# A change to a kernel

A Trainium2 kernel in Tile. Each change is traced through the code before it is run; then its result is given, and at the end why.

## The inputs

From the reference program:

~~~python
D_MODEL = 2048
BATCH = 1
SEQ = 256
DEPTH = 1
DEC_BATCH = 1
DEC_SEQ = 64
PAST_LEN = 256
CHUNK = 64
GMLP_CHUNK = 128
GMLP_WIDTH = D_MODEL
GMLP_GROUPS = 8
GMLP_GROUP_DIM = GMLP_WIDTH // GMLP_GROUPS
N_HEADS = 32
N_KV_HEADS = 4
HEAD_DIM = 64
Q_REP = N_HEADS // N_KV_HEADS
WINDOW = 128
WIN_CHUNKS = WINDOW // CHUNK
ROPE_THETA = 500000.0
ROT_DIM = HEAD_DIM // 4
D_FF = ((8 * D_MODEL // 3 + 255) // 256) * 256
Q_WIDTH = N_HEADS * HEAD_DIM
KV_WIDTH = N_KV_HEADS * HEAD_DIM
IN_COLS = 2 * GMLP_WIDTH + Q_WIDTH + 2 * KV_WIDTH
EPS = 1e-6
NEG = -1e30
kernel_name = "hybrid_gmlp_swa_streaming_step"
_drawn_inputs = setup_inputs
def setup_inputs(seed: int = 0) -> dict:
    key = jax.random.key(seed)
    ks = jax.random.split(key, 24)
    f32 = jnp.float32
    swa_len = min(WINDOW, PAST_LEN)
    def nrm(k, shape, scale):
        return jax.random.normal(k, shape, f32) * scale
    return {
        "x_prompt": nrm(ks[0], (BATCH, SEQ, D_MODEL), 1.0),
        "x_sample": nrm(ks[1], (DEC_BATCH, DEC_SEQ, D_MODEL), 1.0),
        "cache_swa_k": nrm(ks[2], (DEPTH, DEC_BATCH, swa_len, N_KV_HEADS, HEAD_DIM), 1.0),
        "cache_swa_v": nrm(ks[3], (DEPTH, DEC_BATCH, swa_len, N_KV_HEADS, HEAD_DIM), 1.0),
        "norm_mix_g": 1.0 + nrm(ks[4], (DEPTH, D_MODEL), 0.02),
        "w_in": nrm(ks[5], (DEPTH, D_MODEL, IN_COLS), D_MODEL ** -0.5),
        "gmlp_ln_g": 1.0 + nrm(ks[6], (DEPTH, GMLP_WIDTH), 0.02),
        "gmlp_ln_b": nrm(ks[7], (DEPTH, GMLP_WIDTH), 0.02),
        "gmlp_ws": nrm(ks[8], (DEPTH, GMLP_GROUPS, GMLP_CHUNK, GMLP_CHUNK), GMLP_CHUNK ** -0.5),
        "gmlp_bs": 1.0 + nrm(ks[9], (DEPTH, GMLP_GROUPS, GMLP_CHUNK), 0.1),
        "attn_sinks": nrm(ks[10], (DEPTH, N_HEADS), 0.5),
        "w_gate": nrm(ks[11], (DEPTH, D_MODEL, 2 * D_MODEL), D_MODEL ** -0.5),
        "b_gate": nrm(ks[12], (DEPTH, 2 * D_MODEL), 0.02),
        "w_branch_a": nrm(ks[13], (DEPTH, GMLP_WIDTH, D_MODEL), GMLP_WIDTH ** -0.5),
        "w_branch_b": nrm(ks[14], (DEPTH, Q_WIDTH, D_MODEL), Q_WIDTH ** -0.5),
        "w_out": nrm(ks[15], (DEPTH, D_MODEL, D_MODEL), D_MODEL ** -0.5),
        "norm_ffn_g": 1.0 + nrm(ks[16], (DEPTH, D_MODEL), 0.02),
        "w_ffn_gate": nrm(ks[17], (DEPTH, D_MODEL, D_FF), D_MODEL ** -0.5),
        "w_ffn_up": nrm(ks[18], (DEPTH, D_MODEL, D_FF), D_MODEL ** -0.5),
        "w_ffn_down": nrm(ks[19], (DEPTH, D_FF, D_MODEL), D_FF ** -0.5),
        "final_norm_g": 1.0 + nrm(ks[20], (D_MODEL,), 0.02),
    }
def setup_inputs(seed=0):
    import zlib
    import numpy as np
    out = dict(_drawn_inputs(seed))
    spreads = {}
    factors = {'gmlp_ln_g': 7.773,
     'gmlp_ln_b': 7.885,
     'attn_sinks': 31.527,
     'b_gate': 8.0,
     'norm_ffn_g': 4.225,
     'final_norm_g': 23.583}
    for name, (base, spread) in spreads.items():
        noise = np.random.default_rng([zlib.crc32(name.encode()), seed]).standard_normal(out[name].shape)
        drawn = base * np.exp(spread * noise) if base else spread * noise
        out[name] = __import__('jax').numpy.asarray(drawn.astype(out[name].dtype))
    for name, factor in factors.items():
        out[name] = (out[name] * factor).astype(out[name].dtype)
    return out
~~~

## The kernel

This version passes the check below.

~~~python
from contextlib import ExitStack
import numpy as np
import concourse.bass as bass
import concourse.tile as tile
from concourse import mybir
from concourse.masks import make_identity
from concourse._compat import with_exitstack
F32 = mybir.dt.float32
F32R = mybir.dt.float32r
AF = mybir.ActivationFunctionType
ALU = mybir.AluOpType
AX = mybir.AxisListType
PSUM = bass.MemoryType.PSUM
DRAM = bass.MemoryType.DRAM
P = 128
D = 2048
DC = D // P
T = 320
TS = 64
F = 5632
FC = F // P
W = 512
EPS = 1e-6
NPOS = 128 + T
WARM = 8
RAWS = 4
PARTS = 3
FPARTS = (16, 16, 12)
DOWN = [
    [(0, 4), (512, 4), (1024, 4), (1536, 4)],
    [(0, 4), (512, 4), (1024, 4), (1536, 2), (1792, 2)],
]
QV = [("q", 0), ("q", 1), ("v", 0), ("q", 2), ("v", 1), ("q", 3), ("v", 2), ("v", 3)]
QK0 = [14, 24, 18, 12]
NK = [64, 128, 192, 192, 192]
KC = [0, 0, 0, 64, 256]
VB = [[(6, 64)], [(0, 128)], [(0, 128), (2, 64)], [(1, 128), (3, 64)], [(4, 128), (5, 64)]]
def f32(ap):
    return ap.bitcast(F32)
def products(a):
    w_in, w_gate = a["w_in"][0], a["w_gate"][0]
    w_fg, w_fu, w_fd = a["w_ffn_gate"][0], a["w_ffn_up"][0], a["w_ffn_down"][0]
    out = [(w_in, 3 * D)]
    for c, g in QV:
        out.append((w_in, (2 if c == "q" else 1) * D + g * W))
    for w, c0 in (
        (w_gate, D), (a["w_branch_b"][0], 0), (w_in, 0), (w_gate, 0), (a["w_branch_a"][0], 0), (a["w_out"][0], 0)
    ):
        out += [(w, c0 + g * W) for g in range(4)]
    out = [(w, c0, 0, DC, 4) for w, c0 in out]
    f0 = 0
    for nf in FPARTS:
        for g in range(nf // 4):
            out += [(w, f0 * P + g * W, 0, DC, 4) for w in (w_fg, w_fu)]
        out += [(w_fd, c0, f0, nf, nt) for c0, nt in DOWN[f0 + nf == FC]]
        f0 += nf
    return out
@with_exitstack
def tile_hybrid_step(ctx: ExitStack, tc: tile.TileContext, a: dict, outs: list):
    nc = tc.nc
    y_p, y_s, ko_p, vo_p, ko_s, vo_s, gv_s = outs
    w_in, w_gate = a["w_in"][0], a["w_gate"][0]
    w_ba, w_bb, w_out = a["w_branch_a"][0], a["w_branch_b"][0], a["w_out"][0]
    w_fg, w_fu, w_fd = a["w_ffn_gate"][0], a["w_ffn_up"][0], a["w_ffn_down"][0]
    main = ctx.enter_context(tc.tile_pool(name="main", bufs=1))
    wpool = ctx.enter_context(tc.tile_pool(name="wpool", bufs=1))
    tmp = ctx.enter_context(tc.tile_pool(name="tmp", bufs=2))
    psum = ctx.enter_context(tc.tile_pool(name="psum", bufs=8, space=PSUM))
    dram = ctx.enter_context(tc.tile_pool(name="dram", bufs=1, space=DRAM))
    def bank(name):
        return psum.tile([P, 512], F32, tag="bank", name=name)
    now = [0]
    calendar = {}
    def later(slots, fn):
        calendar.setdefault(now[0] + max(1, slots), []).append(fn)
    startup = tc.manual_schedule()
    startup.__enter__()
    def pump():
        now[0] += 1
        for fn in calendar.pop(now[0], []):
            fn()
    def flush():
        while calendar:
            pump()
    def split(hi, lo, src, eng=None):
        if eng is None:
            nc.scalar.activation(hi, src, AF.Copy)
        else:
            eng.tensor_copy(hi, src)
        nc.vector.tensor_tensor(lo, src, f32(hi), op=ALU.subtract)
    plan = []
    for w, c0, k0, nk, nt in products(a):
        plan += [(w, c0, k0 + kb, nt) for kb in range(0, nk, 2)]
    raws, parts = {}, {}
    at_block = [0]
    def fetch(j):
        if j < len(plan):
            w, c0, k, nt = plan[j]
            raws[j] = wpool.tile([P, 2, W], F32, tag="raw", name=f"raw_{j}", bufs=RAWS)
            nc.sync.dma_start(
                raws[j][:, :, : nt * P],
                w[k * P : (k + 2) * P, c0 : c0 + nt * P].rearrange("(c p) m -> p c m", p=P),
            )
    def high(j, eng=None):
        if j < len(plan):
            n = plan[j][3] * P
            hi = wpool.tile([P, 2, W], F32R, tag="hi", name=f"hi_{j}", bufs=PARTS)
            parts[j] = [hi]
            if eng is None:
                nc.scalar.activation(hi[:, :, :n], raws[j][:, :, :n], AF.Copy)
            else:
                eng.tensor_copy(hi[:, :, :n], raws[j][:, :, :n])
    def low(j):
        if j < len(plan):
            n = plan[j][3] * P
            lo = wpool.tile([P, 2, W], F32R, tag="lo", name=f"lo_{j}", bufs=PARTS)
            parts[j].append(lo)
            nc.vector.tensor_tensor(
                lo[:, :, :n], raws.pop(j)[:, :, :n], f32(parts[j][0][:, :, :n]), op=ALU.subtract
            )
    def prepare(j, eng=None):
        high(j, eng)
        low(j)
    def gemm(w, c0, xh, xl, name, k0=0, nk=DC, nt=4):
        ps = [bank(f"mm_{name}_{t}") for t in range(nt)]
        for kb in range(0, nk, 2):
            j = at_block[0]
            at_block[0] += 1
            assert plan[j][1:] == (c0, k0 + kb, nt)
            ahead = j + PARTS - 1
            todo = ahead not in parts
            if todo:
                high(ahead)
            hi, lo = parts.pop(j)
            for t in range(nt):
                cols = slice(t * P, (t + 1) * P)
                for c in range(2):
                    k = kb + c
                    o = ps[t][:, :T]
                    nc.tensor.matmul(o, hi[:, c, cols], xh[:, k, :], start=(k == 0), stop=False)
                    nc.tensor.matmul(o, hi[:, c, cols], xl[:, k, :], start=False, stop=False)
                    nc.tensor.matmul(o, lo[:, c, cols], xh[:, k, :], start=False, stop=(k == nk - 1))
                if t == 1:
                    if todo:
                        low(ahead)
                    fetch(ahead + RAWS)
                if t % 2 == 1:
                    pump()
        return [p[:, :T] for p in ps]
    ident = main.tile([P, P], F32, name="ident")
    make_identity(nc, ident)
    ones = main.tile([P, P], F32, name="ones")
    nc.vector.memset(ones, 1.0)
    eps = main.tile([P, 1], F32, name="eps")
    nc.vector.memset(eps, EPS)
    tok = main.tile([P, 3, D], F32, name="tok")
    nc.gpsimd.memset(tok[TS:P, 2, :], 0.0)
    f1 = main.tile([P, DC, T], F32, name="f1")
    xh = main.tile([P, DC, T], F32R, name="xh")
    xl = main.tile([P, DC, T], F32R, name="xl")
    xs = [(i, P if i < 2 else TS) for i in range(3)]
    vecs = main.tile([96, P], F32, name="vecs")
    vec = main.tile([P, 96], F32, name="vec")
    def load_x(h):
        c = slice(h * W, (h + 1) * W)
        nc.sync.dma_start(tok[:, 0:2, c], a["x_prompt"][0][:, c].rearrange("(t p) d -> p t d", p=P))
        nc.sync.dma_start(tok[0:TS, 2, c], a["x_sample"][0][:, c])
    scrap = main.tile([P, 1], F32, name="scrap")
    nc.scalar.activation(scrap, eps, AF.Sqrt)
    nc.scalar.dma_start(vecs[0:16, :], a["norm_mix_g"][0].rearrange("(c p) -> c p", p=P))
    load_x(0)
    for j in range(RAWS):
        if j in (1, 2, 3):
            load_x(j)
        fetch(j)
    def put_vec(r0, n):
        vt = bank(f"vt_{r0}")
        nc.tensor.transpose(vt[:, 0:n], vecs[r0 : r0 + n, :], ident[r0 : r0 + n, r0 : r0 + n])
        nc.vector.tensor_copy(vec[:, r0 : r0 + n], vt[:, 0:n])
    warm = bank("warm")
    for _ in range(WARM):
        nc.tensor.matmul(warm[:, 0:P], ones, ones, start=True, stop=True)
    put_vec(0, 16)
    def rstd_from(r, var, scale, name):
        n, w = r.shape[0], r.shape[1]
        v = tmp.tile([P, w], F32, tag="e1", name="rv_" + name, bufs=4)[:n]
        t = tmp.tile([P, w], F32, tag="e1", name="rt_" + name, bufs=4)[:n]
        nc.vector.tensor_scalar(v, var, scale, EPS, op0=ALU.mult, op1=ALU.add)
        nc.scalar.activation(r, v, AF.Sqrt)
        nc.vector.reciprocal(r, r)
        nc.vector.tensor_tensor(t, v, r, op=ALU.mult)
        nc.vector.scalar_tensor_tensor(t, t, -0.5, r, ALU.mult, ALU.mult)
        nc.vector.scalar_tensor_tensor(r, t, 1.5, r, ALU.add, ALU.mult)
    ss = main.tile([P, 3, 4], F32, name="ss")
    nc.vector.memset(ss, 0.5)
    rx = main.tile([P, T], F32, name="rx")
    def squares(h, i, n):
        c = slice(h * W, (h + 1) * W)
        x = tok[:n, i, c]
        sq = bank(f"sq_{h}_{i}")[:n]
        if i < 2:
            nc.vector.scalar_tensor_tensor(
                sq, x, 1.0, x, ALU.mult, ALU.mult, accum_out=ss[:n, i, h : h + 1]
            )
        else:
            nc.scalar.activation(sq, x, AF.Square, accum_out=ss[:n, i, h : h + 1])
    rs1 = main.tile([P, 3], F32, name="rs1")
    def x_norm():
        ssum = main.tile([P, 3], F32, name="ssum")
        nc.vector.reduce_sum(ssum, ss, axis=AX.X)
        rstd_from(rs1, ssum, 1.0 / D, "x")
        diag = f1[:, 0:3, 0:P]
        for i, n in xs:
            nc.vector.tensor_scalar_mul(diag[:, i, :], ident, rs1[:, i : i + 1])
        xst["diag"] = diag
    def x_spread():
        rb = bank("rb")
        diag = xst["diag"]
        for i, n in xs:
            nc.tensor.matmul(rb[:, i * P : (i + 1) * P], ones, diag[:, i, :], start=True, stop=True)
        nc.vector.tensor_copy(rx, rb[:, :T])
    def put_rope():
        nc.vector.tensor_tensor(cos_t, cos_t, rx, op=ALU.mult)
        nc.vector.tensor_tensor(sin_t, sin_t, rx, op=ALU.mult)
    xt_d = dram.tile([P, DC, T], F32, name="xt_d")
    xst = {}
    def x_in(k):
        pt = bank(f"xt_{k}")
        for i, n in xs:
            nc.tensor.transpose(pt[:, i * P : (i + 1) * P], tok[:, i, k * P : (k + 1) * P], ident)
        gm = vec[:, k : k + 1]
        nc.scalar.activation(xh[:, k, :], pt[:, :T], AF.Copy, scale=gm)
        nc.vector.scalar_tensor_tensor(
            xl[:, k, :], pt[:, :T], gm, f32(xh[:, k, :]), ALU.mult, ALU.subtract
        )
        xst[k] = pt
    def x_keep(k):
        if k % 4 == 0:
            xst["st"] = tmp.tile([P, 4, T], F32, tag="st", name=f"st_{k}")
        nc.scalar.activation(xst["st"][:, k % 4, :], xst.pop(k)[:, :T], AF.Copy)
        if k % 4 == 3:
            nc.scalar.dma_start(xt_d[:, k - 3 : k + 1, :], xst["st"])
    x_in(0)
    prepare(0, nc.vector)
    x_in(1)
    fetch(RAWS)
    x_keep(0)
    x_in(2)
    prepare(1)
    fetch(RAWS + 1)
    for k in range(3, DC):
        later(k - 2, lambda k=k: x_keep(k - 2))
        later(k - 2, lambda k=k: x_in(k))
    for k in (DC - 2, DC - 1):
        later(k, lambda k=k: x_keep(k))
    for h in range(4):
        for i, n in xs:
            later(4 + 3 * h + i, lambda h=h, i=i, n=n: squares(h, i, n))
    later(16, x_norm)
    later(20, x_spread)
    later(21, put_rope)
    later(7, lambda: nc.scalar.dma_start(vecs[32:48, :], a["norm_ffn_g"][0].rearrange("(c p) -> c p", p=P)))
    later(18, lambda: put_vec(32, 32))
    later(19, lambda: put_vec(64, 32))
    later(7, lambda: nc.scalar.dma_start(vecs[64:96, :], a["b_gate"][0].rearrange("(c p) -> c p", p=P)))
    later(7, lambda: nc.scalar.dma_start(vecs[48:64, :], a["final_norm_g"].rearrange("(c p) -> c p", p=P)))
    attn = tc.tile_pool(name="attn", bufs=1)
    ap = attn.__enter__()
    cos_t = ap.tile([P, T], F32, name="cos_t")
    sin_t = ap.tile([P, T], F32, name="sin_t")
    sink_a = ap.tile([P, 32], F32, name="sink_a")
    ckv = ap.tile([P, 2, 256], F32, tag="qs", name="ckv")
    sink = ap.tile([P, 16], F32, name="sink")
    nsink = ap.tile([P, 16], F32, name="nsink")
    def load_small():
        nc.scalar.dma_start(cos_t, a["rope_c"])
        nc.scalar.dma_start(sin_t, a["rope_s"])
        nc.scalar.dma_start(sink_a, a["attn_sinks"][0].partition_broadcast(P))
        nc.scalar.dma_start(ckv[:, 0, :], a["cache_swa_k"][0, 0].rearrange("t h d -> t (h d)"))
        nc.scalar.dma_start(ckv[:, 1, :], a["cache_swa_v"][0, 0].rearrange("t h d -> t (h d)"))
    def put_sink():
        nc.vector.tensor_copy(sink[0:64, :], sink_a[0:64, 0:32:2])
        nc.vector.tensor_copy(sink[64:128, :], sink_a[64:128, 1:32:2])
        nc.vector.tensor_scalar_mul(nsink, sink, -1.0)
    later(6, load_small)
    later(14, put_sink)
    swp = ap.tile([P, 4, T], F32, name="swp")
    nc.gpsimd.memset(swp, 0.0)
    qr = ap.tile([P, 4, T], F32, name="qr")
    def rope_swap(nt):
        for b in (0, 64):
            nc.scalar.dma_start(swp[b : b + 8, 0:nt, :], qr[b + 8 : b + 16, 0:nt, :])
            nc.scalar.dma_start(swp[b + 8 : b + 16, 0:nt, :], qr[b : b + 8, 0:nt, :])
    def rope_turn(t0):
        t1 = tmp.tile([P, 2, T], F32, tag="st", name="rope_t1")
        cb = cos_t.unsqueeze(1).broadcast_to([P, 2, T])
        sb = sin_t.unsqueeze(1).broadcast_to([P, 2, T])
        q2 = qr[:, t0 : t0 + 2, :]
        nc.vector.tensor_tensor(q2, q2, cb, op=ALU.mult)
        nc.vector.tensor_tensor(t1, swp[:, t0 : t0 + 2, :], sb, op=ALU.mult)
        nc.vector.tensor_tensor(q2, q2, t1, op=ALU.add)
    ka = ap.tile([P, 4, NPOS], F32R, name="ka")
    kl = ap.tile([P, 4, NPOS], F32R, name="kl")
    vv = ap.tile([P, 7, 4, P], F32R, name="vv")
    vat = qr[:, 2:4, :]
    for blk in (2, 3, 5, 6):
        nc.gpsimd.memset(f32(vv[64:P, blk, :, 64:128]), 0.0)
    ck = ap.tile([P, 2, P], F32, name="ck")
    def heads(src):
        return src.rearrange("p (g d) -> p g d", g=4)
    def split_v(blk, src):
        split(vv[:, blk, :, 0:64], vv[:, blk, :, 64:128], heads(src))
    def split_v64(blk, src, b):
        for h in (0, 64):
            nc.scalar.activation(vv[h : h + 64, blk, :, 0:64], heads(src), AF.Copy)
        nc.vector.tensor_tensor(
            vv[0:64, blk, :, 64:128], heads(src), f32(vv[b : b + 64, blk, :, 0:64]), op=ALU.subtract
        )
    def rope_scale():
        nc.vector.tensor_scalar_mul(cos_t, cos_t, 0.125)
        nc.vector.tensor_scalar_mul(sin_t, sin_t, 0.125)
    def put_k(src, g, p0, n):
        b = (g % 2) * 64
        s = slice(p0, p0 + n)
        nc.scalar.activation(ka[0:64, g, s], src, AF.Copy)
        nc.scalar.activation(ka[64:128, g, s], src, AF.Copy)
        for h in (0, 64):
            nc.vector.tensor_tensor(kl[h : h + 64, g, s], src, f32(ka[b : b + 64, g, s]), op=ALU.subtract)
    def put_new_k(g):
        b = (g % 2) * 64
        put_k(qr[b : b + 64, g // 2, 0:256], g, 0, 256)
        put_k(qr[b : b + 64, g // 2, 256:T], g, 384, 64)
    def put_cached_k(g):
        b = (g % 2) * 64
        put_k(ck[b : b + 64, g // 2, :], g, 256, 128)
    def k_out():
        pk = bank("pk")
        for t in range(2):
            nc.tensor.transpose(pk[:, t * P : (t + 1) * P], qr[:, t, 128:256], ident)
            nc.tensor.transpose(pk[0:64, 256 + t * P : 256 + (t + 1) * P], qr[:, t, 256:T], ident)
        kout = tmp.tile([P, 2, 256], F32, tag="st", name="kout")
        nc.scalar.activation(kout[:, 0, :], pk[:, 0:256], AF.Copy)
        nc.scalar.activation(kout[0:64, 1, :], pk[0:64, 256:512], AF.Copy)
        nc.scalar.dma_start(ko_p[0, 0].rearrange("t h d -> t (h d)"), kout[:, 0, :])
        nc.scalar.dma_start(ko_s[0, 0].rearrange("t h d -> t (h d)"), kout[0:64, 1, :])
    def cached():
        pc = bank("pc")
        for t in range(2):
            nc.tensor.transpose(pc[:, t * P : (t + 1) * P], ckv[:, 0, t * P : (t + 1) * P], ident)
        nc.vector.tensor_copy(ck, pc[:, 0:256].rearrange("p (t k) -> p t k", t=2))
        split_v(4, ckv[:, 1, :])
    vn = {}
    def new_v(i, t0, n):
        pv = bank(f"pv_{i}")
        for t in range(2):
            nc.tensor.transpose(pv[:n, t * P : (t + 1) * P], vat[:, t, t0 : t0 + n], ident)
        v = vn[i] = tmp.tile([P, 256], F32, tag="e1", name=f"vn_{i}", bufs=4)[:n]
        nc.vector.tensor_scalar_mul(v, pv[:n, 0:256], rs1[:n, i : i + 1])
        if i > 0:
            dst = vo_p if i == 1 else vo_s
            nc.scalar.dma_start(dst[0, 0].rearrange("t h d -> t (h d)"), v)
    def v_blocks(i):
        v = vn[i]
        if i == 0:
            split_v(0, v)
            split_v64(6, v[0:64], 0)
            nc.vector.tensor_copy(vv[0:64, 1], f32(vv[64:128, 0]))
        elif i == 1:
            split_v64(2, v[0:64], 0)
            split_v64(3, v[64:128], 64)
            nc.scalar.activation(vv[64:128, 1, :, 0:64], heads(v[0:64]), AF.Copy)
            nc.vector.tensor_copy(vv[64:128, 1, :, 64:128], f32(vv[0:64, 2, :, 64:128]))
        else:
            split_v64(5, v, 0)
    ps = gemm(w_in, 3 * D, xh, xl, "kv")
    startup.__exit__(None, None, None)
    for t in range(4):
        nc.scalar.activation(qr[:, t, :], ps[t], AF.Copy)
    later(1, lambda: rope_swap(2))
    later(2, cached)
    for i, n in xs:
        later(6 + i, lambda i=i, n=n: new_v(i, i * P, n))
        later(8 + 2 * i, lambda i=i: v_blocks(i))
    later(6, lambda: rope_turn(0))
    later(9, k_out)
    later(9, rope_scale)
    for g in range(4):
        later(4 + 3 * g, lambda g=g: put_cached_k(g))
        later(10 + 2 * g, lambda g=g: put_new_k(g))
    def q_parts(g, qs):
        qv = qr.rearrange("p t (n q) -> p (t n) q", q=64)
        def hi(e):
            r = slice(64 * e, 64 * e + 64)
            nc.scalar.activation(qs[r, :, e, :], qv[r], AF.Copy)
        def lo(e):
            r, o = slice(64 * e, 64 * e + 64), slice(64 - 64 * e, 128 - 64 * e)
            nc.vector.tensor_tensor(qs[o, :, e, :], qv[r], f32(qs[r, :, e, :]), op=ALU.subtract)
        return hi, lo
    def attend(g, n, qs, st):
        nk, kc = NK[n], KC[n]
        def scores():
            sp = [bank(f"s_{g}_{n}_{i}") for i in range(2)]
            for j in range(4):
                o = sp[j // 2][:, (j % 2) * 256 : (j % 2) * 256 + nk]
                q2 = qs[:, j * 5 + n, :, :].rearrange("p e q -> p (e q)")
                nc.tensor.matmul(o, q2, ka[:, g, kc : kc + nk], start=True, stop=False)
                nc.tensor.matmul(o, q2, kl[:, g, kc : kc + nk], start=False, stop=True)
            st.update(sp=sp)
        def peak():
            sp = st["sp"]
            mx = ap.tile([P, 4], F32, tag="mx", name=f"mx_{g}_{n}", bufs=2)
            for i in range(2):
                v = sp[i].rearrange("p (j k) -> p j k", j=2)[:, :, 0:nk]
                nc.vector.reduce_max(mx[:, 2 * i : 2 * i + 2], v, axis=AX.X)
            nm = ap.tile([P, 4], F32, tag="nm", name=f"nm_{g}_{n}", bufs=2)
            nc.vector.scalar_tensor_tensor(nm, mx, -1.0, nsink[:, 4 * g : 4 * g + 4], ALU.mult, ALU.min)
            es = ap.tile([P, 4], F32, tag="es", name=f"es_{g}_{n}", bufs=2)
            nc.vector.tensor_tensor(es, sink[:, 4 * g : 4 * g + 4], nm, op=ALU.add)
            st.update(nm=nm, es=es)
        def power():
            sp, nm, es = st.pop("sp"), st["nm"], st["es"]
            pr = ap.tile([P, 4, 192], F32, tag="pr", name=f"pr_{g}_{n}")
            den = ap.tile([P, 4], F32, tag="den", name=f"den_{g}_{n}", bufs=2)
            for j in range(4):
                o = sp[j // 2][:, (j % 2) * 256 : (j % 2) * 256 + nk]
                nc.scalar.activation(
                    pr[:, j, 0:nk], o, AF.Exp, bias=nm[:, j : j + 1], accum_out=den[:, j : j + 1]
                )
            nc.scalar.activation(es, es, AF.Exp)
            st.update(pr=pr, den=den)
        def weigh(js):
            den, pr = st["den"], st["pr"]
            if js == (1, 3):
                nc.vector.tensor_tensor(den, den, st["es"], op=ALU.add)
                nc.vector.reciprocal(den, den)
            for j in js:
                p = pr[:, j, 0:nk]
                if j % 2:
                    nc.vector.tensor_scalar_mul(p, p, den[:, j : j + 1])
                else:
                    nc.scalar.activation(p, p, AF.Copy, scale=den[:, j : j + 1])
        nb = nk // 32
        def pack():
            u = ap.tile([P, 6, P], F32, tag="u", name=f"u_{g}_{n}")
            nc.vector.transpose(
                u[:, 0:nb].rearrange("p k (j r) -> p j k r", j=4),
                st["pr"][:, :, 0:nk].rearrange("p j (k c) -> p j k c", c=32),
            )
            d = st["d"] = dram.tile([6, 32, 4, P], F32, tag="pd", name=f"pd_{g}_{n}", bufs=3)
            st["u"] = u
        def spread():
            for b in range(4):
                nc.sync.dma_start(
                    st["d"][0:nb, :, b, :].rearrange("k c x -> c k x"), st["u"][32 * b : 32 * b + 32, 0:nb, :]
                )
        def gather():
            rows = st["d"].rearrange("k c b x -> (k c) (b x)")
            pf = st["pf"] = tmp.tile([P, 2, 512], F32, tag="st", name=f"pf_{g}_{n}")
            k0 = 0
            for i, (blk, kn) in enumerate(VB[n]):
                nc.sync.dma_start(pf[:kn, i, :], rows[k0 : k0 + kn, :])
                k0 += kn
        def part(low):
            if not low:
                st["mm"] = []
            for i, (blk, kn) in enumerate(VB[n]):
                src = st["pf"][:kn, i, :]
                l = vv[:, blk, g, :]
                if kn == P:
                    if not low:
                        st["ph"] = ap.tile([P, 512], F32R, tag="ph", name=f"ph_{g}_{n}")
                        nc.scalar.activation(st["ph"], src, AF.Copy)
                    else:
                        pl = ap.tile([P, 512], F32R, tag="pl", name=f"pl_{g}_{n}")
                        nc.vector.tensor_tensor(pl, src, f32(st["ph"]), op=ALU.subtract)
                        st["mm"] += [(l, st["ph"]), (l, pl)]
                else:
                    if not low:
                        st["p2"] = ap.tile([P, 512], F32R, tag="p2", name=f"p2_{g}_{n}")
                        nc.scalar.activation(st["p2"][0:64], src, AF.Copy)
                    else:
                        p2 = st["p2"]
                        nc.vector.tensor_tensor(p2[64:128], src, f32(p2[0:64]), op=ALU.subtract)
                        st["mm"] += [(l, p2)]
        def values():
            po = st["po"] = bank(f"o_{g}_{n}")
            mm = st["mm"]
            for i, (l, r) in enumerate(mm):
                nc.tensor.matmul(po, l, r, start=(i == 0), stop=(i == len(mm) - 1))
        def lower():
            st["ol"] = tmp.tile([64, 512], F32, tag="st", name=f"ol_{g}_{n}")
            nc.scalar.activation(st["ol"], st["po"][64:128], AF.Copy)
        def total():
            pov = st.pop("po").rearrange("p (e h j r) -> p e j h r", e=2, h=2, j=4)
            olv = st["ol"].rearrange("p (e h j r) -> p e j h r", e=2, h=2, j=4)
            oc = slice(4 * g, 4 * g + 4)
            tq = slice(n * 64, (n + 1) * 64)
            for e in range(2):
                nc.vector.tensor_tensor(
                    f1[64 * e : 64 * e + 64, oc, tq].rearrange("p j (h r) -> p j h r", h=2),
                    pov[0:64, e], olv[:, e], op=ALU.add
                )
        return (
            (0, scores), (1, peak), (2, power), (3, lambda: weigh((1, 3))), (4, lambda: weigh((0, 2))),
            (5, pack), (6, spread), (8, gather), (11, lambda: part(False)), (12, lambda: part(True)),
            (14, values), (15, lower), (16, total),
        )
    def q_done(g, ps):
        for t in range(4):
            nc.scalar.activation(qr[:, t, :], ps[t], AF.Copy)
        qs = ap.tile([P, 20, 2, 64], F32R, tag="qs", name=f"qs_{g}")
        hi, lo = q_parts(g, qs)
        later(1, lambda: rope_swap(4))
        later(5, lambda: rope_turn(0))
        later(7, lambda: rope_turn(2))
        at = QK0[g]
        later(at - 5, lambda: hi(0))
        later(at - 4, lambda: lo(0))
        later(at - 3, lambda: hi(1))
        later(at - 2, lambda: lo(1))
        for n in range(5):
            for dt, step in attend(g, n, qs, {}):
                later(at + 5 * n + dt, step)
    bst = main.tile([P, 3, 4, 6], F32, name="bst")
    def v_done(g, ps):
        vst = {}
        for t in range(4):
            v = tmp.tile([P, T], F32, tag="e1", name=f"v_{g}_{t}", bufs=4)
            nc.vector.tensor_tensor(v, ps[t], rx, op=ALU.mult)
            def curve(v=v):
                nc.scalar.activation(v, v, AF.Gelu_apprx_tanh)
            def turn(t=t, v=v):
                pt = vst[t] = bank(f"vt_{g}_{t}")
                for i, n in xs:
                    nc.tensor.transpose(pt[:n, i * P : (i + 1) * P], v[:, i * P : i * P + n], ident)
            def put(t=t):
                pt = vst.pop(t)
                c = slice((4 * g + t) * P, (4 * g + t + 1) * P)
                nc.vector.tensor_copy(tok[:, 0:2, c], pt[:, 0:256].rearrange("p (i c) -> p i c", i=2))
                nc.scalar.activation(tok[0:64, 2, c], pt[0:64, 256:384], AF.Copy)
            later(1, curve)
            later(3 + t, turn)
            later(4 + t, put)
        def stats():
            for i, n in xs:
                nc.vector.bn_stats(bst[:n, i, g, :], tok[:n, i, g * W : (g + 1) * W])
        later(9, stats)
    for c, g in QV:
        if c == "q":
            q_done(g, gemm(w_in, 2 * D + g * W, xh, xl, f"q{g}"))
        else:
            v_done(g, gemm(w_in, D + g * W, xh, xl, f"v{g}"))
    late = {}
    def open_late():
        attn.__exit__(None, None, None)
        lp = ctx.enter_context(tc.tile_pool(name="late", bufs=1))
        late["pool"] = lp
        late["yh"] = lp.tile([P, DC, T], F32R, name="yh")
        late["yl"] = lp.tile([P, DC, T], F32R, name="yl")
        late["mv"] = lp.tile([P, 3, 2], F32, name="mv")
        late["rv"] = lp.tile([P, 3], F32, name="rln")
    def split_o(m):
        for k in range(m, m + 2):
            split(late["yh"][:, k, :], late["yl"][:, k, :], f1[:, k, :])
    def v_aggr():
        mv, rv = late["mv"], late["rv"]
        nc.vector.memset(mv, 1.0)
        for i, n in xs:
            nc.vector.bn_aggr(mv[:n, i, :], bst[:n, i].rearrange("p a b -> p (a b)"))
        rstd_from(rv, mv[:, :, 1], 1.0, "v")
    def v_load(g):
        c = slice(g * W, (g + 1) * W)
        gb = late["pool"].tile([P, 2, W], F32, tag="gb", name=f"gb_{g}", bufs=2)
        nc.scalar.dma_start(gb[:, 0, :], a["gmlp_ln_g"][0, c].partition_broadcast(P))
        nc.scalar.dma_start(gb[:, 1, :], a["gmlp_ln_b"][0, c].partition_broadcast(P))
        late["gb", g] = gb
    def v_norm(g, i, n):
        mv, rv, gb = late["mv"], late["rv"], late["gb", g]
        v = tok[:n, i, g * W : (g + 1) * W]
        nc.vector.tensor_scalar(v, v, mv[:n, i, 0:1], rv[:n, i : i + 1], op0=ALU.subtract, op1=ALU.mult)
        nc.vector.tensor_tensor(v, v, gb[:n, 0, :], op=ALU.mult)
        nc.vector.tensor_tensor(v, v, gb[:n, 1, :], op=ALU.add)
    def load_ws():
        lp = late["pool"]
        late["wst"] = lp.tile([P, 8, P], F32, name="wst")
        late["bsb"] = lp.tile([P, 8, P], F32, name="bsb")
        late["wsr"] = tmp.tile([P, 8, P], F32, tag="st", name="wsr")
        nc.scalar.dma_start(late["wsr"], a["gmlp_ws"][0].rearrange("g i j -> i g j"))
        nc.scalar.dma_start(late["bsb"], a["gmlp_bs"][0].partition_broadcast(P))
    def turn_ws(h):
        pw = bank(f"pw_{h}")
        for g in range(4):
            nc.tensor.transpose(pw[:, g * P : (g + 1) * P], late["wsr"][:, 4 * h + g, :], ident)
        nc.vector.tensor_copy(late["wst"][:, 4 * h : 4 * h + 4, :], pw.rearrange("p (g i) -> p g i", g=4))
        if h == 1:
            nc.vector.memset(late["wst"][64:128, :, 0:64], 0.0)
    at = 19
    later(at - 2, open_late)
    for k in range(0, DC, 2):
        later(at - 2 + k // 2 + 1, lambda k=k: split_o(k))
    later(at + 3, v_aggr)
    for g in range(4):
        later(at + max(1, 9 * g - 2), lambda g=g: v_load(g))
        for i, n in xs:
            later(at + 6 + 9 * g + 3 * i, lambda g=g, i=i, n=n: v_norm(g, i, n))
    later(at + 43, lambda: nc.scalar.dma_start(gv_s[0, 0], tok[0:64, 2, :]))
    later(at + 36, load_ws)
    later(at + 40, lambda: turn_ws(0))
    later(at + 41, lambda: turn_ws(1))
    def sigmoid(dst, ps, b0, g):
        for t in range(4):
            m = 4 * g + t
            z = dst(m)
            nc.vector.tensor_tensor(z, ps[t], rx, op=ALU.mult)
            nc.scalar.activation(z, z, AF.Sigmoid, bias=vec[:, b0 + m : b0 + m + 1])
    ps = gemm(w_gate, D, xh, xl, "gb0")
    gate0 = tmp.tile([P, 4, T], F32, tag="st", name="gate0")
    def gate_b(m):
        return gate0[:, m, :] if m < 4 else f1[:, m, :]
    sigmoid(gate_b, ps, 80, 0)
    for g in range(1, 4):
        sigmoid(gate_b, gemm(w_gate, D + g * W, xh, xl, f"gb{g}"), 80, g)
    flush()
    yh, yl = late["yh"], late["yl"]
    for g in range(4):
        ps = gemm(w_bb, g * W, yh, yl, f"bb{g}")
        for t in range(4):
            m = 4 * g + t
            nc.vector.tensor_tensor(f1[:, m, :], ps[t], gate_b(m), op=ALU.mult)
    wst, bsb = late["wst"], late["bsb"]
    s_t = {}
    def spatial(m):
        gr = m // 2
        c = slice(m * P, (m + 1) * P)
        sp = bank(f"sg_{m}")
        for i in range(2):
            nc.tensor.matmul(sp[:, i * P : (i + 1) * P], tok[:, i, c], wst[:, gr, :], start=True, stop=True)
        nc.tensor.matmul(sp[:, 256:T], tok[:, 2, c], wst[:, gr, 0:64], start=True, stop=True)
        if m % 4 == 0:
            s_t["s"] = tmp.tile([P, 4, T], F32, tag="st", name=f"s_{m}")
        s = s_t["s"][:, m % 4, :]
        nc.vector.tensor_tensor(
            s[:, 0:256].rearrange("p (i k) -> p i k", i=2),
            sp[:, 0:256].rearrange("p (i k) -> p i k", i=2),
            bsb[:, gr, :].unsqueeze(1).broadcast_to([P, 2, P]),
            op=ALU.add,
        )
        nc.vector.tensor_tensor(s[:, 256:T], sp[:, 256:T], bsb[:, gr, 0:64], op=ALU.add)
    def apply(m, u, s):
        nc.vector.tensor_tensor(u, u, s, op=ALU.mult)
        split(yh[:, m, :], yl[:, m, :], u)
    for g in range(4):
        for t in range(4):
            later(6 + 2 * t, lambda m=4 * g + t: spatial(m))
        ps = gemm(w_in, g * W, xh, xl, f"u{g}")
        for t in range(4):
            u = tmp.tile([P, T], F32, tag="e1", name=f"u_{4 * g + t}", bufs=4)
            nc.vector.tensor_tensor(u, ps[t], rx, op=ALU.mult)
            nc.scalar.activation(u, u, AF.Gelu_apprx_tanh)
            later(1 + t, lambda m=4 * g + t, u=u, s=s_t["s"][:, t, :]: apply(m, u, s))
    ga = tok.rearrange("p i d -> p (i d)")[:, 0 : DC * T].rearrange("p (m t) -> p m t", m=DC)
    for g in range(4):
        sigmoid(lambda m: ga[:, m, :], gemm(w_gate, g * W, xh, xl, f"ga{g}"), 64, g)
    def mix(m, e):
        nc.vector.tensor_tensor(e, e, f1[:, m, :], op=ALU.add)
        split(xh[:, m, :], xl[:, m, :], e)
    flush()
    for g in range(4):
        ps = gemm(w_ba, g * W, yh, yl, f"ba{g}")
        for t in range(4):
            m = 4 * g + t
            e = tmp.tile([P, T], F32, tag="e1", name=f"m_{m}", bufs=4)
            nc.vector.tensor_tensor(e, ps[t], ga[:, m, :], op=ALU.mult)
            later(1 + t, lambda m=m, e=e: mix(m, e))
    later(5, lambda: nc.scalar.dma_start(f1, xt_d))
    acc = late["pool"].tile([P, T], F32, name="acc")
    r2 = late["pool"].tile([P, T], F32, name="r2")
    def ffn_in(m):
        x1 = f1[:, m, :]
        gm = vec[:, 32 + m : 33 + m]
        nc.scalar.activation(yh[:, m, :], x1, AF.Copy, scale=gm)
        nc.vector.scalar_tensor_tensor(yl[:, m, :], x1, gm, f32(yh[:, m, :]), ALU.mult, ALU.subtract)
        sq = tmp.tile([P, T], F32, tag="e1", name=f"sq_{m}", bufs=4)
        if m == 0:
            nc.scalar.activation(acc, x1, AF.Square)
        else:
            nc.scalar.activation(sq, x1, AF.Square)
            nc.vector.tensor_tensor(acc, acc, sq, op=ALU.add)
    for g in range(4):
        ps = gemm(w_out, g * W, xh, xl, f"wo{g}")
        for t in range(4):
            m = 4 * g + t
            nc.vector.tensor_tensor(f1[:, m, :], ps[t], f1[:, m, :], op=ALU.add)
            later(1 + t, lambda m=m: ffn_in(m))
    def ffn_norm():
        pss = bank("pss")
        nc.tensor.matmul(pss[:, :T], ones, acc, start=True, stop=True)
        rstd_from(r2, pss[:, :T], 1.0 / D, "f")
    later(6, ffn_norm)
    def act(m, e, s):
        nc.vector.tensor_tensor(e, e, s, op=ALU.mult)
        split(xh[:, m, :], xl[:, m, :], e)
    sqs = {}
    def out_square(m):
        x2 = f1[:, m, :]
        if m == 0:
            nc.scalar.activation(acc, x2, AF.Square)
        else:
            sqs[m] = tmp.tile([P, T], F32, tag="e1", name=f"ysq_{m}", bufs=4)
            nc.scalar.activation(sqs[m], x2, AF.Square)
            if m < DC - 1:
                nc.vector.tensor_tensor(acc, acc, sqs[m], op=ALU.add)
    def out_gain(m):
        x2 = f1[:, m, :]
        nc.scalar.activation(x2, x2, AF.Copy, scale=vec[:, 48 + m : 49 + m])
    def out_turn(m, act=False):
        c = slice(m * P, (m + 1) * P)
        pt = bank(f"y_{m}")
        for i, n in xs:
            nc.tensor.transpose(pt[:n, i * P : (i + 1) * P], f1[:, m, i * P : i * P + n], ident)
        pv = pt[:, 0:256].rearrange("p (i c) -> p i c", i=2)
        if act:
            nc.scalar.activation(tok[:, 0:2, c], pv, AF.Copy)
            nc.scalar.activation(tok[0:64, 2, c], pt[0:64, 256:384], AF.Copy)
        else:
            nc.vector.tensor_copy(tok[:, 0:2, c], pv)
            nc.vector.tensor_copy(tok[0:64, 2, c], pt[0:64, 256:384])
    f0 = 0
    for nf in FPARTS:
        for g in range(nf // 4):
            c0 = f0 * P + g * W
            ps = gemm(w_fg, c0, yh, yl, f"fg{f0 + 4 * g}")
            sg = tmp.tile([P, 4, T], F32, tag="st", name=f"sg_{f0 + 4 * g}")
            for t in range(4):
                nc.vector.tensor_tensor(sg[:, t, :], ps[t], r2, op=ALU.mult)
                nc.scalar.activation(sg[:, t, :], sg[:, t, :], AF.Silu)
            ps = gemm(w_fu, c0, yh, yl, f"fu{f0 + 4 * g}")
            for t in range(4):
                e = tmp.tile([P, T], F32, tag="e1", name=f"h_{f0 + 4 * g + t}", bufs=4)
                nc.vector.tensor_tensor(e, ps[t], r2, op=ALU.mult)
                later(1 + t, lambda m=4 * g + t, e=e, s=sg[:, t, :]: act(m, e, s))
        last = f0 + nf == FC
        if last:
            nc.scalar.activation(scrap, eps, AF.Sqrt)
        for c0, nt in DOWN[last]:
            ps = gemm(w_fd, c0, xh, xl, f"fd{f0}_{c0}", k0=f0, nk=nf, nt=nt)
            for t in range(nt):
                m = c0 // P + t
                nc.vector.tensor_tensor(f1[:, m, :], ps[t], f1[:, m, :], op=ALU.add)
                if last and m < DC - 2:
                    later(1 + 2 * t, lambda m=m: out_square(m))
                    later(1 + 2 * t, lambda m=m: out_gain(m))
                    later(2 + 2 * t, lambda m=m: out_turn(m))
        f0 += nf
    flush()
    for m in (DC - 2, DC - 1):
        out_square(m)
    pss = bank("pss_y")
    for i, n in xs:
        for j, q in enumerate((acc, sqs[DC - 1])):
            nc.tensor.matmul(
                pss[:n, 2 * i : 2 * i + 2], q[:, i * P : i * P + n], ones[:, 0:2], start=(j == 0), stop=(j == 1)
            )
    sfs = late["pool"].tile([P, 3], F32, name="sfs")
    r3 = late["pool"].tile([P, 3], F32, name="r3")
    nc.vector.memset(sfs, 1.0)
    for m in (DC - 2, DC - 1):
        out_gain(m)
        out_turn(m, act=True)
    nc.vector.tensor_copy(sfs[:, 0:2], pss[:, 0:4:2])
    nc.vector.tensor_copy(sfs[0:TS, 2:3], pss[0:TS, 4:5])
    rstd_from(r3, sfs, 1.0 / D, "y")
    for h in range(2):
        c = slice(h * D // 2, (h + 1) * D // 2)
        for i, n in xs:
            y = tok[:n, i, c]
            if i == 1:
                nc.scalar.activation(y, y, AF.Copy, scale=r3[:n, i : i + 1])
            else:
                nc.vector.tensor_scalar_mul(y, y, r3[:n, i : i + 1])
            dst = y_p[0][i * P : (i + 1) * P, c] if i < 2 else y_s[0][:, c]
            (nc.scalar if i == 1 else nc.sync).dma_start(dst, y)
_INS = [
    "x_prompt", "x_sample", "cache_swa_k", "cache_swa_v", "norm_mix_g", "w_in", "gmlp_ln_g", "gmlp_ln_b",
    "gmlp_ws", "gmlp_bs", "attn_sinks", "w_gate", "b_gate", "w_branch_a", "w_branch_b", "w_out",
    "norm_ffn_g", "w_ffn_gate", "w_ffn_up", "w_ffn_down", "final_norm_g",
]
_OUTS = [
    ((1, 256, 2048), "float32"),
    ((1, 64, 2048), "float32"),
    ((1, 1, 128, 4, 64), "float32"),
    ((1, 1, 128, 4, 64), "float32"),
    ((1, 1, 64, 4, 64), "float32"),
    ((1, 1, 64, 4, 64), "float32"),
    ((1, 1, 64, 2048), "float32"),
]
def _rope_tables():
    half = 8
    inv = np.float32(500000.0) ** (-(np.arange(half, dtype=np.float32) * np.float32(2.0) / np.float32(16)))
    ang = np.arange(T, dtype=np.float32)[None, :] * inv.astype(np.float32)[:, None]
    c = np.ones((P, T), np.float32)
    s = np.zeros((P, T), np.float32)
    for b in (0, 64):
        for o, sign in ((0, -1.0), (half, 1.0)):
            c[b + o : b + o + half] = np.cos(ang.astype(np.float64))
            s[b + o : b + o + half] = sign * np.sin(ang.astype(np.float64))
    return {"rope_c": c, "rope_s": s}
def kernel(**inputs):
    import concourse.bacc as _bacc
    from concourse.bass_utils import run_bass_kernel_spmd as _run
    nc = _bacc.Bacc("TRN2", target_bir_lowering=False, num_devices=1)
    host = {n: np.ascontiguousarray(inputs[n]) for n in _INS}
    host.update(_rope_tables())
    arrays, aps = {}, {}
    for name, arr in host.items():
        arrays[f"in_{name}_dram"] = arr
        aps[name] = nc.dram_tensor(
            f"in_{name}_dram", arr.shape, mybir.dt.from_np(arr.dtype), kind="ExternalInput"
        ).ap()
    outs = []
    for i, (shape, dtype) in enumerate(_OUTS):
        dt = mybir.dt.from_np(np.dtype(dtype))
        outs.append(nc.dram_tensor(f"out_{i}_dram", shape, dt, kind="ExternalOutput").ap())
    with tile.TileContext(nc) as tc:
        tile_hybrid_step(tc, aps, outs)
    r = _run(nc, [arrays], core_ids=[0])
    return tuple(r.results[0][f"out_{i}_dram"] for i in range(len(_OUTS)))
~~~

## The check

Each version is built for the chip and then run in the instruction-level simulator with its race detector on. The run must end, and the outputs must be finite and agree with the reference within bounds. A version can fail by a data race, a semaphore race, a deadlock, NaN or inf, wrong values, a read of memory that it has not written, or a refusal by the build. The simulator fills memory that was never written with NaN and refuses most reads of bytes that still belong to an earlier tile. Tile gives a tile its slot at its first write; tiles of one tag take their slots in the order in which the code first writes them, while other ready work may be reordered; a deadlock over slots is found when the kernel is built.

## Change 1, to the kernel above

~~~diff
--- before.py
+++ after.py
@@ -73,8 +73,7 @@
     calendar = {}
     def later(slots, fn):
         calendar.setdefault(now[0] + max(1, slots), []).append(fn)
-    startup = tc.manual_schedule()
-    startup.__enter__()
+    ctx.enter_context(tc.manual_schedule())
     def pump():
         now[0] += 1
         for fn in calendar.pop(now[0], []):
@@ -373,7 +372,6 @@
         else:
             split_v64(5, v, 0)
     ps = gemm(w_in, 3 * D, xh, xl, "kv")
-    startup.__exit__(None, None, None)
     for t in range(4):
         nc.scalar.activation(qr[:, t, :], ps[t], AF.Copy)
     later(1, lambda: rope_swap(2))
~~~

### Trace

1. Hunk 1 replaces `startup = tc.manual_schedule()` and its `__enter__` with `ctx.enter_context(tc.manual_schedule())`. The scope now lasts until `ctx` unwinds at the end of `tile_hybrid_step`. Hunk 2 deletes `startup.__exit__(None, None, None)` after the `kv` product. No shape, index, pool, tag or `bufs` value changes. What changes is how everything from the first `qr` copy onward is ordered. Tags under test are `bank` (8), `st` (2), `e1` (4) and the `attn` tags.

2. Is any name left dangling? `startup` has no other use. `ctx` also holds the pools and unwinds in reverse, so the manual scope closes after `late` and before `dram`, `psum`, `tmp`, `wpool` and `main`. The printed lines do not show whether that matters. No data operand changes, so legality and space stay as they were.

3. What does the scope do? By its name, and by its use around the startup, it keeps the written order instead of the priority order. Under the free schedule, a first write that lacks a slot can wait while later ready work runs and releases one. In written order that escape is gone. At each first write of a tile, a slot must be free, or be freed by instructions written earlier.

4. The slot clock. `gemm` with `nk=16, nt=4` has 8 blocks and pumps at t=1 and t=3, so it takes 16 pumps. No pump runs before `kv`. `now` at the ends: kv 16, q0 32, q1 48, v0 64, q2 80, v1 96, q3 112, v2 128, v3 144, gb0 160.

5. Late end: does `gate0` collide with attention in tag `st`? Group 3 starts at 112+12=124, n=4 starts at 144, and `total` falls at 160, the last pump of gb0. `gate0` is written after that. `open_late` runs at 144+17=161, after all `attn` uses. `wsr` occupies the other slot from 199 to 204 and finishes before `s_0`. This place closes.

6. Tag `st` inside attention. `pf` is first written by `gather` at dt 8 and last read by `part(True)` at dt 12. `ol` is written by `lower` at dt 15 and last read by `total` at dt 16. Tiles n are 5 pumps apart. `pf` of n+1 therefore lives over dt 13 to 17 while `ol` of n lives over 15 to 16, and both slots are full for that interval. Any third `st` tile written then has no slot.

7. The third user is `rope_turn`, with `t1 = tmp.tile([P, 2, T], F32, tag="st", ...)`, at +5 and +7 after each q product.
 - q0: 37 and 39, before any attention `st` tile.
 - q1: 53 and 55. Group 0 starts at 46, with `pf` n=0 over 54 to 58 and its first `ol` at 61. One slot is free.
 - q2: 85 and 87. Group 1 starts at 48+24=72. `pf` n=0 lives over 80 to 84, `pf` n=1 over 85 to 89, and `ol` n=0 over 87 to 88.
 - q3: 117 and 119. Group 2 starts at 98; `pf` n=2 lives over 116 to 120 and `ol` n=1 over 118 to 119. The `total` at 119 was registered at 80, the rope call at 112, so `total` is written first and that slot is released.

8. Is the collision at 87 real within the slot? `calendar` lists run in append order. `lower` of group 1, n=0 was appended at now=48, and `rope_turn(2)` of q2 at now=80. So `ol_1_0` is written first, by `nc.scalar.activation(st["ol"], ...)`. `pf_1_1` is already held since 85. Then `nc.vector.tensor_tensor(t1, swp[...], sb, ...)` makes the first write of a third `st` tile.

9. Could an earlier-written reader release one? `ol_1_0` is last read by `total` at 88, a VectorE add. `pf_1_1` is read by the ScalarE copies at 88 and last by VectorE subtractions at 89. All are written after `rope_turn(2)`. The Trainium skill's PSUM page calls VectorE's queue strict FIFO. The `t1` write therefore waits for a release by VectorE instructions behind it in the same stream: a cycle. Under the free schedule, `part` and `total` may be placed ahead of the `t1` write, which is how the passing version gets through.

10. Remaining places. `kout` at 25 and the first rope tile at 22 precede attention, so `st` has room. Projection banks use four during a product, and two score banks last only two pumps; no shortage is needed for the finding. Dependencies are still tracked, so no race follows from the scope.

11. Ranking: the `st` shortage at pump 87 is independent of timing, being fixed by written order, and would be met while slots are assigned during the build. No value fault precedes it. The one reliance is that the scope preserves written order, which its name and startup role support. The forecast is a slot deadlock.

Verdict before the run: it deadlocks (chance of passing: 8 in 100).

### Result

The version deadlocked.

~~~text
DeadlockException: Deadlock detected!
Tile rope_t1_2266 (needed by I-2268, InstTensorTensor from kernel.py::299) is waiting for a slot of tag 'st' of pool 'tmp' (bufs=2); all of that tag's slots are held by ol_1_0_2251, pf_1_1_2207.
Tile raw_50_2313 (needed by I-2314, InstDMACopy from kernel.py::99) is waiting for a slot of tag 'raw' of pool 'wpool' (bufs=4); all of that tag's slots are held by raw_46_2101, raw_47_2154, raw_48_2205, raw_49_2249.
If the tiles on a line above must be live at the same time, raise bufs= for their tag or give some of them another tag.
  line 822, in kernel: with tile.TileContext(nc) as tc:
~~~

## Trying a fix

Steps 8 and 9 found it: `rope_t1_2266` is the first write at pump 87, with `ol_1_0_2251` and `pf_1_1_2207` in both `st` slots. `raw_50_2313` follows: `low(46)`, which releases `raw_46_2101`, is behind it on VectorE. The sine product needs no third `st` tile.

~~~diff
--- before.py
+++ after.py
@@ -292,5 +292,5 @@
             nc.scalar.dma_start(swp[b + 8 : b + 16, 0:nt, :], qr[b : b + 8, 0:nt, :])
     def rope_turn(t0):
-        t1 = tmp.tile([P, 2, T], F32, tag="st", name="rope_t1")
+        t1 = swp[:, t0 : t0 + 2, :]
         cb = cos_t.unsqueeze(1).broadcast_to([P, 2, T])
         sb = sin_t.unsqueeze(1).broadcast_to([P, 2, T])
~~~

The product overwrites `swp` in place, so attention keeps only `pf` and `ol` in `st`. `rope_swap` rewrites the 16 rotated rows of each half before the next use, and the other rows stay zero. No space is added. Recounting in written order gives at most four `e1`, eight `bank` and four `raw` tiles. A full-length scope could still expose a miscounted tag, but none is apparent. Chance of passing: 88 in 100.

The patched version passed the check.

The run confirms that removing the third `st` user is enough, with `tc.manual_schedule()` still open to the end; the patched version was not run on a chip. The patch cures the fault for the check and keeps the whole change. The next `rope_swap` must not overwrite `swp` before the sum has read it, but that order was already there: `rope_swap` reads the new copies in `qr`, and those copies follow the sum that wrote `qr`. `rope_turn` was the only third `st` user during attention.

## Why change 1 failed

The rule: under this scope, the first write of a tile needs a slot that is free or is freed by work that does not wait behind that write; work written later on the same engine does wait. It comes from the written order that the scope imposes, and the holders named in the message bear it out. Before the change, `startup.__exit__` after the `kv` product left attention to the free schedule, which could likely place the releasing reads first.

On a chip. The build stops while the instructions are being ordered, so no program exists and nothing reaches a chip.

The trace in hindsight. Steps 6 to 9 decided it, and their pump numbers recount. The q3 case in step 7 also recounts as safe, since `total` was appended before the rope call.

Steps 3 and 11 inferred from the scope's name and startup role that it keeps written order. The message supports this by naming exactly the holders of that order, and the pass of the patched version under the same scope agrees with it. The last sentence of step 3 is stricter than the fault needs: the message also shows `raw_50_2313`, whose DMA is written after the `t1` write, waiting on another queue. The queues therefore appear to keep their order separately, and work written later on another engine might still free a slot; here both last reads are on VectorE. How the free schedule ordered the passing kernel's work stays likely, since no printed line shows it.

To carry over. When a change extends `tc.manual_schedule()` over code formerly scheduled freely, list for each shared tag the tiles live at each calendar pump, including append order within a pump. Check that every first write finds a slot that is free or released by work that does not wait behind that write.
